# A change to a kernel

A Trainium2 kernel in raw Bass. Each change is traced through the code before it is run; then its result is given, and at the end why.

## The inputs

From the reference program:

~~~python
D_MODEL = 2048
BATCH = 1
SEQ = 256
DEPTH = 1
PLE_DIM = 256
D_MIX = D_MODEL
MLSTM_HEADS = 4
MLSTM_HEAD_DIM = (D_MIX // 2) // MLSTM_HEADS
MLSTM_WIDTH = MLSTM_HEADS * MLSTM_HEAD_DIM
MLSTM_CHUNK = 64
FOX_HEADS = 8
FOX_HEAD_DIM = (D_MIX - MLSTM_WIDTH) // FOX_HEADS
FOX_WIDTH = FOX_HEADS * FOX_HEAD_DIM
FOX_BLOCK = 128
D_FF = ((8 * D_MODEL // 3 + 255) // 256) * 256
CONV_WIDTH = 3
EPS = 1e-6
IN_SIZES = (MLSTM_WIDTH, MLSTM_WIDTH, MLSTM_WIDTH, MLSTM_WIDTH, MLSTM_HEADS, MLSTM_HEADS,
            FOX_WIDTH, FOX_WIDTH, FOX_WIDTH, FOX_HEADS)
IN_TOTAL = sum(IN_SIZES)
CHUNK = 64
LEFT_CHUNKS = 8
BAND = LEFT_CHUNKS + 1
N_HEADS = 16
HEAD_DIM = 64
ATTN_WIDTH = N_HEADS * HEAD_DIM
MAX_REL = 128
POOL_WINDOWS = (2, 4, 8, 16)
N_POOL_GROUPS = len(POOL_WINDOWS)
POOL_WIDTH = D_MODEL // 2
POOL_GROUP = POOL_WIDTH // N_POOL_GROUPS
IN_WIDTH = 3 * ATTN_WIDTH + POOL_WIDTH + 2 * D_MODEL
D_FF_2 = ((8 * D_MODEL + 3 * 256 - 1) // (3 * 256)) * 256
def setup_inputs(seed=0):
    out = dict(first_inputs(seed))
    for name, value in second_inputs(seed + 1).items():
        if name != "x":
            out[name + "_2"] = value
    return out
def setup_inputs(seed=0):
    import zlib
    import numpy as np
    out = dict(_drawn_inputs(seed))
    spreads = {}
    factors = {'mlstm_out_g': 6.953,
     'fox_q_g': 8.0,
     'fox_k_g': 8.0,
     'ffn_norm_g': 3.861,
     'conv_b': 5.473,
     'ple_norm_g': 64.0,
     'norm_mix_2': 7.353,
     'rel_bias_2': 30.205,
     'pool_scale_2': 21.942,
     'norm_ffn_2': 22.087,
     'norm_final_2': 7.413}
    for name, (base, spread) in spreads.items():
        noise = np.random.default_rng([zlib.crc32(name.encode()), seed]).standard_normal(out[name].shape)
        drawn = base * np.exp(spread * noise) if base else spread * noise
        out[name] = __import__('jax').numpy.asarray(drawn.astype(out[name].dtype))
    for name, factor in factors.items():
        out[name] = (out[name] * factor).astype(out[name].dtype)
    return out
~~~

## The kernel

This version passes the check below. Parts that the changes do not touch are left out, as marked.

~~~python
from contextlib import ExitStack
import concourse.bass as bass
from concourse import mybir
F32 = mybir.dt.float32
F32R = mybir.dt.float32r
ALU = mybir.AluOpType
ACT = mybir.ActivationFunctionType
AX = mybir.AxisListType
ds = bass.ds
P = 128
SLOTS = 4
KS = 2
# ... lines 13 to 15 left out
def sandwich_kernel(nc, A, out, bias_scratch):
    S, D = A["x"].shape[1:]
    T = S // P
    KD = D // P
    NB = D // W
    MH, FH = A["mlstm_gate_bias"].shape[1] // 2, A["fox_f_bias"].shape[1]
    MW = A["mlstm_out_g"].shape[1]
    MD = MW // MH
    FD = A["fox_q_g"].shape[1]
    FF = A["w_down"].shape[1]
    KF = FF // P
    PLE = A["p"].shape[3]
    AH, RB = A["rel_bias_2"].shape[1:]
    G = A["pool_w_2"].shape[1]
    PG = A["pool_w_2"].shape[2]
    AW = A["w_branch_a_2"].shape[1]
# ... lines 32 to 34 left out
    POOL_WINDOWS = [2 ** (g + 1) for g in range(G)]
    NG = 2 * MH + FH
    assert (S, D, MH, MD, FH, FD) == (256, 2048, 4, 256, 8, 128) and FF % W == 0 and KF % KS == 0 and NB == 4
    assert PLE == KS * P and AD == 64 and MAXREL == P and PG == 2 * P and G * PG == D // 2
    def rows(w, c0, k0, n):
        return w[k0 * P:(k0 + n) * P, ds(c0, W)].rearrange("(k p) c -> p k c", p=P)
    w_in, w_out, w_up, w_down = A["w_in"][0], A["w_out"][0], A["w_up"][0], A["w_down"][0]
    w_gate, w_proj = A["w_ple_gate"][0], A["w_ple_proj"][0]
    w_in2, w_a2, w_b2, w_out2 = A["w_in_2"][0], A["w_branch_a_2"][0], A["w_branch_b_2"][0], A["w_out_2"][0]
    w_gu2, w_dn2 = A["w_gate_up_2"][0], A["w_down_2"][0]
    FOX0 = 4 * MW + 2 * MH
    def mlstm_rows(h, which, k):
        v = w_in[k * P:(k + 1) * P, 2 * MW * which:2 * MW * (which + 1)]
        return v.rearrange("p (j h c) -> p h j c", j=2, h=MH)[:, ds(h, 1)].rearrange("p o j c -> p (o j) c")
    def fox_rows(h, k):
        v = w_in[k * P:(k + 1) * P, FOX0:FOX0 + 3 * FH * FD]
        return v.rearrange("p (j h c) -> p h j c", j=3, h=FH)[:, ds(h, 1)].rearrange("p o j c -> p (o j) c")
    def rel_rows(b, k):
# ... lines 53 to 59 stand in the diff
        "up": (FF // W, 16, 1, (FF // W,) * 4),
        "down": (NB // 2, KF, 1, (NB, NB, 1, 0)),
        "proj": (NB // 2, 2, 1, (0, 0, 0, 0)),
        "gate": (NB // 2, 16, 1, (NB, NB, 0, 0)),
        "rel": (AH // 4, 16, 2, (AH, AH, AH, AH // 2 + G)),
# ... lines 65 to 67 left out
        "down2": (NB // 2, KF, 1, (0, 0, 0, 0)),
    }
    STAGE0, PAIR0, LAND0, DMAS = {}, {}, {}, {}
    USE0 = [{}, {}, {}, {}]
    stage = pair = land = 0
    use = [0, 0, 0, 0]
    for name, (pairs, stages, dmas, uses) in PHASES.items():
        STAGE0[name], PAIR0[name], LAND0[name], DMAS[name] = stage, pair, land, dmas
        for b in range(4):
            USE0[b][name] = use[b]
# ... lines 78 to 80 left out
    T1, T2, X1, X2 = range(4)
    class Window:
        def __init__(self, phase, i, first, stages, par, width=W, pair=None):
            self.i, self.first, self.n, self.par, self.width = i, first, stages, par, width
# ... lines 85 to 90 left out
        def slot(self, j):
            return (self.first + j) % SLOTS
        def stages_to(self, j):
            return self.i * self.per + (self.stage0 + self.first + j + 1)
        def landed(self, j):
            per_turn = 16 * self.dmas
            return self.i * (per_turn * self.per // SLOTS) + (self.land0 + per_turn * ((self.first + j) // SLOTS + 1))
# ... lines 98 to 112 left out
    with ExitStack() as ctx:
        def sb(name, shape, dt=F32, where=ctx):
            return where.enter_context(nc.sbuf_tensor(name, shape, dt))
        def sem(name):
            return ctx.enter_context(nc.semaphore(name))
# ... lines 118 to 123 left out
        xt_hi = sb("xt_hi", [P, KD, S], F32R)
        xt_lo = sb("xt_lo", [P, KD, S], F32R)
        sq_out = sb("sq_out", [P, W])
        ident = sb("ident", [P, P])
        anti = sb("anti", [P, P])
        ones = sb("ones", [P, S])
        gains = sb("gains", [P, 5 * KD + 2 * (MW // P) + 2])
        convs = sb("convs", [P, 4 * KF])
# ... lines 132 to 142 left out
        g_mix, g_ffn, g_ple, g_mix2, g_ffn2 = (KD * n for n in range(5))
# ... lines 144 to 147 left out
        NGAIN = g_fk + 1
        def group(tensors, where):
            return [sb(name, shape, dt, where) for name, shape, dt in tensors]
        with ExitStack() as start:
            gain_rows, conv_rows, bias_ext = group([
# ... lines 153 to 164 left out
        with ExitStack() as second:
# ... lines 166 to 168 left out
            mt_hi, mt_lo, s_s, rqt_s, rkt_s, rp_s, rpt_s, dt_s, pw = group([
                ("mt_hi", [P, KD, S], F32R), ("mt_lo", [P, KD, S], F32R),
                ("s_s", [P, 2, T, W], F32), ("rqt_s", [P, S], F32), ("rkt_s", [P, S], F32),
                ("rp_s", [P, 2, S + P], F32), ("rpt_s", [P, 2, S + P], F32),
                ("dt_s", [P, 2, S], F32), ("pw", [P, 2, PG], F32)], second)
        (yt_hi, yt_lo, wg_raw, wg_hi, wg_lo, bias_bc, gl, lsx, crow, cols, em, diag_m, diag_f, mask_m, mask_f,
         qk_s, v_s, so_s, qt_s, kt_s, dw_s, pt_s, y_s, f_s, fqk_s, fsq_s, fqt_s, fkt_s, fg_s, fp_s, fpt_s) = group([
            ("yt_hi", [P, KD, S], F32R), ("yt_lo", [P, KD, S], F32R),
            ("wg_raw", [P, KD, NG], F32), ("wg_hi", [P, KD, NG], F32R), ("wg_lo", [P, KD, NG], F32R),
            ("bias_bc", [P, NG], F32), ("gl", [P, T, NG], F32), ("lsx", [P, 8, T, MH + FH], F32),
            ("crow", [8, 6, S], F32), ("cols", [P, T, NG], F32), ("em", [P, T, MH], F32),
            ("diag_m", [MH, MH, S], F32), ("diag_f", [FH, FH, S], F32),
# ... lines 181 to 183 left out
            ("pt_s", [P, S + P], F32), ("y_s", [P, T, MD], F32),
            ("f_s", [P, 2, T, 3 * FD], F32), ("fqk_s", [P, T, 2 * FD], F32), ("fsq_s", [P, T, 2 * FD], F32),
            ("fqt_s", [P, S], F32), ("fkt_s", [P, S], F32), ("fg_s", [P, S + P], F32),
            ("fp_s", [P, S + P], F32), ("fpt_s", [P, S + P], F32)], ctx)
        acc = [[ctx.enter_context(nc.psum_tensor(f"acc{par}{t}", [P, W], F32)) for t in range(T)] for par in range(2)]
        bank = [ctx.enter_context(nc.psum_tensor(name, [P, W], F32)) for name in ("T1", "T2", "X1", "X2")]
        raw_landed = [sem(f"raw_landed{s}") for s in range(SLOTS)]
        hi_made = sem("hi_made")
        lo_made = sem("lo_made")
        stage_used = sem("stage_used")
        acc_read = [sem(f"acc_read{par}") for par in range(2)]
        bank_read = [sem(f"bank_read{b}") for b in range(4)]
        glu_hi = sem("glu_hi")
        slot_waited = sem("slot_waited")
        x_landed = [sem(f"x_landed{n}") for n in range(NB)]
        square_done = sem("square_done")
        meansq_done = sem("meansq_done")
        meansq_eps = sem("meansq_eps")
        rstd_done = sem("rstd_done")
        res_turned = sem("res_turned")
# ... lines 204 to 217 stand in the diff
        m_turned, m_kt, m_scored, m_decay, m_weight, m_probs = (sem(n) for n in (
            "m_turned", "m_kt", "m_scored", "m_decay", "m_weight", "m_probs"))
        m_qt, m_so, m_num, m_nd, m_dmax, m_den, m_rden, m_sq, m_eps, m_rs, m_comb, m_y, m_yturned, m_yhi = (sem(n) for n in (
            "m_qt", "m_so", "m_num", "m_nd", "m_dmax", "m_den", "m_rden", "m_sq", "m_eps", "m_rs", "m_comb", "m_y",
            "m_yturned", "m_yhi"))
        f_sq, f_ss, f_eps, f_rs, f_norm, f_turned, f_qt, f_scored, f_bias, f_logit, f_max, f_nmax, f_exp, f_rinv, f_probs, \
            f_pturned, f_out, f_yhi = (sem(n) for n in (
                "f_sq", "f_ss", "f_eps", "f_rs", "f_norm", "f_turned", "f_qt", "f_scored", "f_bias", "f_logit", "f_max",
                "f_nmax", "f_exp", "f_rinv", "f_probs", "f_pturned", "f_out", "f_yhi"))
        a_turned, g_turned, conv_step, hid_act, hid_hi, hid_lo = (sem(n) for n in (
            "a_turned", "g_turned", "conv_step", "hid_act", "hid_hi", "hid_lo"))
        p_landed, p_turned, p_hi, pp_made, gated, res_done = (sem(n) for n in (
            "p_landed", "p_turned", "p_hi", "pp_made", "gated", "res_done"))
        btile_landed, btile_made, pw_landed = sem("btile_landed"), sem("btile_made"), sem("pw_landed")
        r_turned, r_qt, r_pooled, r_scored, r_max, r_nmax, r_exp, r_rinv, r_probs, r_pturned, r_out, r_yhi, \
            y_pool, y_phi, r_vused = (sem(n) for n in (
                "r_turned", "r_qt", "r_pooled", "r_scored", "r_max", "r_nmax", "r_exp", "r_rinv", "r_probs", "r_pturned",
                "r_out", "r_yhi", "y_pool", "y_phi", "r_vused"))
        b_scaled, merged_made = sem("b_scaled"), sem("merged_made")
        gfin_landed, out_made, stored = sem("gfin_landed"), sem("out_made"), sem("stored")
# ... lines 238 to 243 left out
        def _(sp):
            for n in range(NB):
                sp.dma_start(xres[:, :, n * W:(n + 1) * W],
                             A["x"][0][:, n * W:(n + 1) * W].rearrange("(t p) c -> p t c", p=P)).then_inc(x_landed[n], 16)
# ... lines 248 to 317 left out
        def _(act):
            def hi(w, after={}):
                for j in range(w.n):
# ... lines 321 to 323 left out
                    act.activation(whi[:, s, :, 0:w.width], raw[:, s, :, 0:w.width], ACT.Copy).then_inc(hi_made, 1)
                    for piece in after.get(j, []):
                        piece()
            def square(phase, n, ready, count):
                norm = NORM[phase]
                act.wait_ge(ready, count)
                for t in range(T):
                    reached(act, square_done, T * (NB * norm + n) + t)
                    act.activation(sq_out[:], xres[:, t, n * W:(n + 1) * W], ACT.Square,
                                   accum_out=sumsq[:, norm, t, n:n + 1]).then_inc(square_done, 1)
            def split(phase, n, dst, gain):
                r = RES0[phase] + n
                for kk in range(4):
                    act.wait_ge(res_turned, 2 * r + 1 + kk // 2)
                    k = 4 * n + kk
# ... lines 339 to 374 stand in the diff
                act.wait_ge(stage_used, w.end())
                act.activation(qk_s[:, 0, :], acc[0][0][:], ACT.Copy, scale=rstd[:, 0, 0:1]).then_inc(acc_read[0], 1)
            def m_copy_qt(h):
                act.wait_ge(m_turned, 2 * h + 1)
                act.activation(qt_s[:, :, :].rearrange("p a b -> p (a b)"), bank[T1][:], ACT.Copy).then_inc(bank_read[T1], 1)
            def m_exp(h):
                act.wait_ge(bank_read[X2], USE0[X2]["mlstm"] + h + 1)
                act.activation(dw_s[:, 0:S], dw_s[:, 0:S], ACT.Exp, bias=cols[:, 0, ds(h, 1)]).then_inc(m_weight, 1)
                act.activation(dw_s[:, S:S + P], dw_s[:, S:S + P], ACT.Exp, bias=cols[:, 1, ds(h, 1)]).then_inc(m_weight, 1)
# ... lines 384 to 392 left out
                    act.activation(sq_out[:, 0:MD], bank[T1][:, t * MD:(t + 1) * MD], ACT.Square,
                                   scale=M_RDEN[:, t:t + 1], accum_out=M_MS[:, t:t + 1]).then_inc(m_sq, 1)
            def m_split(h):
                act.wait_ge(m_yturned, h + 1)
# ... lines 397 to 414 stand in the diff
                act.wait_ge(stage_used, w.end())
                act.activation(f_s[:, w.par, 0, :], acc[w.par][0][:, 0:3 * FD], ACT.Copy,
                               scale=rstd[:, 0, 0:1]).then_inc(acc_read[w.par], 1)
            def f_copy_qt(b):
                act.wait_ge(f_turned, b + 1)
                act.activation(fqt_s[:], bank[T1][:, 0:S], ACT.Copy, scale=gains[:, g_fq:g_fq + 1]).then_inc(f_qt, 1)
                act.activation(fkt_s[:], bank[T1][:, S:2 * S], ACT.Copy, scale=gains[:, g_fk:g_fk + 1]).then_inc(bank_read[T1], 1)
# ... lines 422 to 426 left out
            def f_copy_pt(b):
                act.wait_ge(f_pturned, b + 1)
                act.activation(fpt_s[:], bank[T2][:, 0:S + P], ACT.Copy).then_inc(bank_read[T2], 1)
            def f_split(b):
                act.wait_ge(f_out, b + 1)
                act.activation(yt_hi[:, ds(b + MW // P, 1), :].rearrange("p o c -> p (o c)"), bank[X2][:, 0:S], ACT.Copy).then_inc(f_yhi, 1)
# ... lines 433 to 439 left out
            _, m_last = pair_windows("mlstm", MH - 1)
# ... lines 441 to 445 left out
            with act.Fori(1, FH // 2) as i:
# ... lines 447 to 470 left out
            def ffn_gelu(i):
                act.wait_ge(bank_read[T2], USE0[T2]["up"] + i + 1)
                act.activation(hid[:], hid[:], ACT.Gelu).then_inc(hid_act, 1)
            def ffn_split(i):
                act.wait_ge(bank_read[X2], USE0[X2]["up"] + i + 1)
                act.activation(ht_hi[:, ds(4 * i, 4), :], hid[:], ACT.Copy).then_inc(hid_hi, 1)
            def glu_split(i):
                for half_ in range(2):
                    act.wait_ge(a_turned, 2 * (FF // W + i) + 1 + half_)
                    act.activation(ht_hi[:, ds(4 * i + 2 * half_, 2), :].rearrange("p a b -> p (a b)"), bank[T1 + half_][:],
                                   ACT.Copy).then_inc(glu_hi, 1)
# ... lines 482 to 494 left out
            def p_split():
                act.wait_ge(p_turned, 1)
                act.activation(pt_hi[:].rearrange("p a b -> p (a b)"), bank[X1][:], ACT.Copy).then_inc(p_hi, 1)
# ... lines 498 to 505 left out
            def pp_evac(n):
                w = proj_windows()[n]
                act.wait_ge(stage_used, w.end())
                act.activation(pp[:, 0, n * W:(n + 1) * W], acc[w.par][0][:], ACT.Copy).then_inc(acc_read[w.par], 1)
# ... lines 510 to 534 left out
            def r_copy_qt(b):
                act.wait_ge(r_turned, b + 1)
                act.activation(rqt_s[:], bank[T1][:, 0:S], ACT.Copy, scale=AD ** -0.5).then_inc(r_qt, 1)
                act.activation(rkt_s[:], bank[T1][:, S:2 * S], ACT.Copy).then_inc(bank_read[T1], 1)
# ... lines 539 to 546 left out
            def r_copy_pt(b):
                act.wait_ge(r_pturned, 2 * b + 1)
                act.activation(rpt_s[:, 0, :], bank[T1][:, 0:S + P], ACT.Copy).then_inc(bank_read[T1], 1)
            def r_split(b):
                act.wait_ge(r_out, b + 1)
                act.activation(xt_hi[:, ds(b, 1), :].rearrange("p o c -> p (o c)"), bank[X1][:, 0:S], ACT.Copy).then_inc(r_yhi, 1)
            def pool_split(g):
                act.wait_ge(y_pool, g + 1)
                for e in range(2):
                    act.activation(xt_hi[:, ds(2 * g + (AW // P + e), 1), :].rearrange("p o c -> p (o c)"), bank[X2][:, e * S:(e + 1) * S],
                                   ACT.Copy, scale=gains[:, ds(2 * g + (g_pool + e), 1)]).then_inc(y_phi, 1)
# ... lines 558 to 602 left out
            act.dma_start(gfin[:], A["norm_final_2"].rearrange("(o c) -> o c", o=1).partition_broadcast(P).rearrange("p o c -> p (o c)")).then_inc(gfin_landed, 16)
            for n in range(1, NB):
                hi(ws[n], {3: [lambda: square("down2", n - 1, acc_read[ws[n - 1].par], 2 * ws[n - 1].block + 2)]})
            square("down2", NB - 1, acc_read[ws[-1].par], 2 * ws[-1].block + 2)
        @block.vector
        def _(dve):
            def lo(w, after={}):
                for j in range(w.n):
                    s = w.slot(j)
                    dve.wait_ge(hi_made, w.stages_to(j))
                    dve.tensor_tensor(wlo[:, s, :, 0:w.width], raw[:, s, :, 0:w.width],
                                      whi[:, s, :, 0:w.width].bitcast(F32), ALU.subtract).then_inc(lo_made, 1)
# ... lines 615 to 618 left out
            def split(phase, n, dst_hi, dst_lo, gain):
                r = RES0[phase] + n
                for kk in range(4):
                    dve.wait_ge(split_hi, 4 * r + 2 * (kk // 2) + 2)
                    k = 4 * n + kk
                    src = bank[kk // 2][:, (kk % 2) * S:(kk % 2 + 1) * S]
                    high = flat(dst_hi[:, ds(k, 1), :]).bitcast(F32)
                    low = flat(dst_lo[:, ds(k, 1), :])
                    scale = 1.0 if gain is None else gains[:, gain + k:gain + k + 1]
                    done = dve.scalar_tensor_tensor(low, src, scale, high, ALU.mult, ALU.subtract)
                    if kk % 2:
                        done.then_inc(bank_read[kk // 2], 1)
            def add(n, w):
                dve.wait_ge(stage_used, w.end())
                for t in range(T):
                    x = xres[:, t, n * W:(n + 1) * W]
                    dve.tensor_tensor(x, acc[w.par][t][:], x, ALU.add).then_inc(acc_read[w.par], 1)
            def mean(phase):
# ... lines 637 to 647 stand in the diff
                instruction.then_inc(logit_step, 1)
                dve.wait_ge(logit_step, step[0])
            FG = slice(MH, NG)
            def logits():
                dve.wait_ge(logits_made, 1)
                dve.wait_ge(rstd_done, 1)
                dve.wait_ge(bias_landed, 32)
                for t in range(T):
# ... lines 656 to 662 stand in the diff
                dve.wait_ge(logit_exp, 1)
                logit(dve.tensor_scalar(lsx[:, 3], lsx[:, 2], 2.0, None, ALU.add))
                logit(dve.reciprocal(lsx[:, 4], lsx[:, 3]))
                logit(dve.tensor_tensor(lsx[:, 5], lsx[:, 2], lsx[:, 4], ALU.mult))
                logit(dve.tensor_tensor(lsx[:, 6], lsx[:, 5], lsx[:, 5], ALU.mult))
# ... lines 668 to 673 left out
            def row_scans():
                dve.wait_ge(rows_turned, 1)
                dve.wait_ge(const_made, N_CONST)
                one = ones[0:MH, :]
                dve.tensor_tensor_scan(crow[0:MH, 0], one, bank[X1][0:MH, S:2 * S], 0.0, ALU.mult, ALU.add).then_inc(row_step, 1)
                dve.tensor_tensor_scan(crow[0:FH, 4], ones[0:FH, :], bank[X2][0:FH, 0:S], 0.0, ALU.mult, ALU.add)\
# ... lines 680 to 686 stand in the diff
                dve.tensor_scalar(crow[0:FH, 5], crow[0:FH, 4], -1.0, None, ALU.mult).then_inc(row_step, 1)
                dve.wait_ge(row_step, 4)
                dve.tensor_scalar(crow[0:MH, 2], crow[0:MH, 2], -1.0, None, ALU.mult).then_inc(row_step, 1)
            def col_copy():
                dve.wait_ge(cols_turned, 1)
                dve.tensor_copy(cols[:, :, :].rearrange("p t c -> p (t c)"), bank[X1][:, 0:T * NG]).then_inc(bank_read[X1], 1)
            def m_evac_qk(w):
                dve.wait_ge(stage_used, w.end())
                dve.tensor_scalar(qk_s[:, 1, :], acc[0][1][:], rstd[:, 0, 1:2], None, ALU.mult).then_inc(acc_read[0], 1)
# ... lines 696 to 699 left out
            def m_log_decay(h):
                dve.wait_ge(m_scored, 2 * h + 1)
                dve.tensor_tensor(dw_s[:], bank[X2][:, 0:S + P], mask_m[:], ALU.add).then_inc(bank_read[X2], 1)
# ... lines 703 to 712 left out
            def m_denominator(h):
# ... lines 714 to 717 left out
                dve.wait_ge(bank_read[T2], USE0[T2]["mlstm"] + 3 * h + 2)
# ... lines 719 to 724 left out
            def m_output(h):
# ... lines 726 to 728 left out
                for t in range(T):
                    done = dve.scalar_tensor_tensor(y_s[:, t, :], bank[T1][:, t * MD:(t + 1) * MD], M_COMB[:, t:t + 1],
                                                    so_s[:, t, :], ALU.mult, ALU.mult)
                done.then_inc(bank_read[T1], 1)
            def m_split(h):
                dve.wait_ge(m_yhi, 2 * h + 2)
                for d in range(2):
                    done = dve.scalar_tensor_tensor(
                        flat(yt_lo[:, ds(2 * h + d, 1), :]), bank[T2][:, d * S:(d + 1) * S],
                        gains[:, ds(2 * h + (g_mlstm + d), 1)],
                        flat(yt_hi[:, ds(2 * h + d, 1), :]).bitcast(F32), ALU.mult, ALU.subtract)
                done.then_inc(bank_read[T2], 1)
            def mlstm(h, first):
# ... lines 742 to 748 stand in the diff
                    after_a = {0: [lambda: m_weights(prev)], 3: [lambda: m_evac_v(prev, pb)],
                               5: [lambda: m_denominator(prev)], 7: [lambda: m_mean(prev)]}
                    after_b[0] = [lambda: m_output(prev)]
# ... lines 752 to 757 stand in the diff
            def f_evac(b, w):
                dve.wait_ge(stage_used, w.end())
                dve.tensor_scalar(f_s[:, w.par, 1, :], acc[w.par][1][:, 0:3 * FD], rstd[:, 0, 1:2], None, ALU.mult)\
                    .then_inc(acc_read[w.par], 1)
            def f_sums(b):
                dve.wait_ge(f_sq, b + 1)
                dve.tensor_reduce(F_SS, fsq_s[:].rearrange("p t (j d) -> p (t j) d", d=FD), AX.X, ALU.add).then_inc(f_ss, 1)
                dve.wait_ge(f_ss, b + 1)
                dve.tensor_scalar(F_SS, F_SS, 1.0 / FD, EPS, ALU.mult, ALU.add).then_inc(f_eps, 1)
            def f_row_bias(b):
                dve.wait_ge(f_scored, 2 * b + 1)
                dve.scalar_tensor_tensor(fg_s[:, 0:P], bank[X2][:, 0:P], cols[:, 0, ds(b + 2 * MH, 1)], mask_f[:, 0:P],
                                         ALU.add, ALU.add)
                dve.scalar_tensor_tensor(fg_s[:, P:P + S], bank[X2][:, 0:S], cols[:, 1, ds(b + 2 * MH, 1)], mask_f[:, P:P + S],
                                         ALU.add, ALU.add).then_inc(bank_read[X2], 1)
            def f_logits(b):
                dve.wait_ge(f_scored, 2 * b + 2)
                dve.wait_ge(bank_read[X2], USE0[X2]["fox"] + 2 * b + 1)
                dve.scalar_tensor_tensor(fg_s[:], bank[X1][:, 0:S + P], FD ** -0.5, fg_s[:], ALU.mult, ALU.add)\
                    .then_inc(bank_read[X1], 1)
                dve.wait_ge(bank_read[X1], USE0[X1]["fox"] + b + 1)
# ... lines 779 to 788 left out
            def f_split(b):
                dve.wait_ge(f_yhi, b + 1)
                dve.tensor_tensor(flat(yt_lo[:, ds(b + MW // P, 1), :]), bank[X2][:, 0:S],
                                  flat(yt_hi[:, ds(b + MW // P, 1), :]).bitcast(F32), ALU.subtract).then_inc(bank_read[X2], 1)
# ... lines 793 to 889 left out
            def p_split():
                dve.wait_ge(p_hi, 1)
                dve.tensor_tensor(pt_lo[:].rearrange("p a b -> p (a b)"), bank[X1][:],
                                  pt_hi[:].rearrange("p a b -> p (a b)").bitcast(F32), ALU.subtract).then_inc(bank_read[X1], 1)
# ... lines 894 to 945 left out
            def r_normalise(b, use):
                dve.wait_ge(bank_read[X2], USE0[X2]["rel"] + use + 1)
# ... lines 948 to 957 left out
            def r_split(b):
                dve.wait_ge(r_yhi, b + 1)
                dve.tensor_tensor(flat(xt_lo[:, ds(b, 1), :]), bank[X1][:, 0:S],
                                  flat(xt_hi[:, ds(b, 1), :]).bitcast(F32), ALU.subtract).then_inc(bank_read[X1], 1)
            def pool_split(g):
# ... lines 963 to 968 left out
                done.then_inc(bank_read[X2], 1)
# ... lines 970 to 1037 left out
        def _(pe):
            def free(b, phase, n):
                reached(pe, bank_read[b], USE0[b][phase] + n)
            def multiply(w, high, low, k0=0, before={}, after={}):
                reached(pe, acc_read[w.par], 2 * w.block)
                for j in range(w.n):
                    for piece in before.get(j, []):
                        piece()
                    s = w.slot(j)
                    pe.wait_ge(lo_made, w.stages_to(j))
                    for kk in range(KS):
                        k = k0 + KS * j + kk
                        for t in range(T):
                            out_ = acc[w.par][t][:, 0:w.width]
                            h_, l_ = high[:, k, t * P:(t + 1) * P], low[:, k, t * P:(t + 1) * P]
                            wh_, wl_ = whi[:, s, kk, 0:w.width], wlo[:, s, kk, 0:w.width]
                            pe.matmul(out_, h_, wh_, start=(j == 0 and kk == 0), stop=False)
                            pe.matmul(out_, h_, wl_, start=False, stop=False)
                            done = pe.matmul(out_, l_, wh_, start=False, stop=(j == w.n - 1 and kk == KS - 1))
                    done.then_inc(stage_used, 1)
                    for piece in after.get(j, []):
                        piece()
            def turn(src, phase, n, ready, count):
                if ready is not None:
                    pe.wait_ge(ready, count)
                for half_ in range(2):
                    free(half_, phase, n)
                    for kk in range(2):
                        for t in range(T):
                            c = (2 * half_ + kk) * P
                            done = pe.transpose(bank[half_][:, kk * S + t * P:kk * S + (t + 1) * P], src(t, c), ident[:])
                    done.then_inc(res_turned, 1)
            def split_ready(phase, n):
# ... lines 1071 to 1100 stand in the diff
                    done = pe.transpose(bank[X2][0:FH, t * P:(t + 1) * P], gl[:, t, 2 * MH:NG], ident[:])
# ... lines 1102 to 1108 stand in the diff
                        done = pe.transpose(bank[X1][:, t * NG + c:t * NG + c + n], crow[0:n, row, tok], ident[0:n, 0:n])
                done.then_inc(cols_turned, 1)
            def m_turn(h, w):
                pe.wait_ge(acc_read[0], 2 * w.block + 2)
                for j in range(2):
                    free(T1 + j, "mlstm", (2 + j) * h)
                    for d in range(2):
                        for t in range(T):
                            c = j * MD + d * P
                            done = pe.transpose(bank[T1 + j][:, d * S + t * P:d * S + (t + 1) * P], qk_s[:, t, c:c + P], ident[:])
                    done.then_inc(m_turned, 1)
            def m_scores(h):
                free(X2, "mlstm", h)
# ... lines 1122 to 1125 left out
                pe.matmul(bank[X2][:, 0:S], ones[0:MH, 0:P], row, start=True, stop=True)
                pe.matmul(bank[X2][:, S:S + P], ones[0:MH, 0:P], row1, start=True, stop=True).then_inc(m_scored, 1)
                pe.wait_ge(bank_read[T1], USE0[T1]["mlstm"] + 2 * h + 1)
                pe.wait_ge(bank_read[T2], USE0[T2]["mlstm"] + 3 * h + 1)
                free(X1, "mlstm", h)
# ... lines 1131 to 1135 left out
            def m_numerator(h):
                pe.wait_ge(bank_read[X1], USE0[X1]["mlstm"] + h + 1)
                pe.wait_ge(acc_read[1], 2 * (PAIR0["mlstm"] + h) + 2)
                free(T1, "mlstm", 2 * h + 1)
                free(T2, "mlstm", 3 * h + 1)
# ... lines 1141 to 1146 left out
            def m_out_turn(h):
                pe.wait_ge(bank_read[T1], USE0[T1]["mlstm"] + 2 * h + 2)
                free(T2, "mlstm", 3 * h + 2)
                for d in range(2):
                    for t in range(T):
                        done = pe.transpose(bank[T2][:, d * S + t * P:d * S + (t + 1) * P], y_s[:, t, d * P:(d + 1) * P], ident[:])
                done.then_inc(m_yturned, 1)
# ... lines 1154 to 1166 stand in the diff
                mlstm(h, False)
            def f_turn(b):
                pe.wait_ge(f_norm, b + 1)
                free(T1, "fox", b)
                for j in range(2):
                    for t in range(T):
                        done = pe.transpose(bank[T1][:, j * S + t * P:j * S + (t + 1) * P], fqk_s[:, t, j * FD:(j + 1) * FD], ident[:])
                done.then_inc(f_turned, 1)
                free(X2, "fox", 2 * b)
                pe.matmul(bank[X2][:, 0:S], ones[0:FH, 0:P], diag_f[:, ds(b, 1), :].rearrange("p o c -> p (o c)"),
                          start=True, stop=True).then_inc(f_scored, 1)
            def f_scores(b):
                pe.wait_ge(bank_read[T1], USE0[T1]["fox"] + b + 1)
                free(X1, "fox", b)
                pe.matmul(bank[X1][:, 0:P], fqt_s[:, 0:P], fkt_s[:, 0:P], start=True, stop=True)
                pe.matmul(bank[X1][:, P:P + S], fqt_s[:, P:S], fkt_s[:], start=True, stop=True).then_inc(f_scored, 1)
            def f_weights_turn(b):
                pe.wait_ge(f_probs, b + 1)
                free(T2, "fox", b)
                for n in range(3):
                    done = pe.transpose(bank[T2][:, n * P:(n + 1) * P], fp_s[:, n * P:(n + 1) * P], ident[:])
                done.then_inc(f_pturned, 1)
            def f_output(b, par):
                pe.wait_ge(bank_read[T2], USE0[T2]["fox"] + b + 1)
                free(X2, "fox", 2 * b + 1)
                pe.matmul(bank[X2][:, 0:S], f_s[:, par, 0, 2 * FD:3 * FD], fpt_s[:, 0:S], start=True, stop=False)
                pe.matmul(bank[X2][:, P:S], f_s[:, par, 1, 2 * FD:3 * FD], fpt_s[:, S:S + P], start=False, stop=True)\
# ... lines 1194 to 1201 left out
            multiply(w0, xt_hi, xt_lo, after={2: [lambda: m_numerator(MH - 1)]})
# ... lines 1203 to 1212 left out
            multiply(ws[0], yt_hi, yt_lo,
                     before={6: [lambda: pe.wait_ge(bank_read[X2], USE0[X2]["fox"] + 2 * FH - 2)],
                             7: [lambda: pe.wait_ge(bank_read[X2], USE0[X2]["fox"] + 2 * FH)]},
# ... lines 1216 to 1246 left out
            def hidden_then_down(up, down, turned, w_last, extra={}):
# ... lines 1248 to 1252 left out
                multiply(ws[0], ht_hi, ht_lo, after=ffn_tail(up, FF // W - 1),
                         before={KF // KS - 2: [lambda: pe.wait_ge(*split_)]})
# ... lines 1255 to 1268 left out
            pe.wait_ge(bank_read[X1], USE0[X1]["down"] + 1)
# ... lines 1270 to 1293 left out
            def r_scores(b, par, use):
                pe.wait_ge(bank_read[T1], USE0[T1]["rel"] + 2 * b + 1)
# ... lines 1296 to 1312 left out
            def r_output(b, par):
                pe.wait_ge(bank_read[T1], USE0[T1]["rel"] + 2 * b + 2)
                pe.wait_ge(bank_read[T2], USE0[T2]["rel"] + 2 * b + 2)
# ... lines 1316 to 1322 left out
            def pool_output(g):
                pe.wait_ge(pw_landed, g * 16 + 16)
                pe.wait_ge(bank_read[T2], USE0[T2]["rel"] + 4 * g + 3)
# ... lines 1326 to 1356 left out
            def mixers_split():
                pe.wait_ge(bank_read[X1], USE0[X1]["rel"] + 2 * last + 2)
                pe.wait_ge(bank_read[X2], USE0[X2]["rel"] + 3 * G)
# ... lines 1360 to 1369 left out
        def _(pool):
# ... lines 1371 to 1393 left out
            pool.dma_start(bias_ext[:, 0:RB], A["rel_bias_2"][0]).then_inc(ext_landed, 16)
# ... lines 1395 to 1426 left out
            pool.dma_start(p_s[:], A["p"][0, 0].rearrange("(t p) c -> p t c", p=P)).then_inc(p_landed, 16)
# ... lines 1428 to 1438 left out
            pool.wait_ge(band_set, 1 + 2 * G)
# ... lines 1440 to 1442 left out
            pool.wait_ge(band_set, 1 + 4 * G)
# ... lines 1444 to 1456 left out
            def pool_weights(g):
                pool.dma_start(pw[:], A["pool_w_2"][0, ds(g, 1)].rearrange("o (k p) e -> p (o k) e", p=P)).then_inc(pw_landed, 16)
# ... lines 1459 to 1492 left out
~~~

## The check

Each version is built for the chip and then run in the instruction-level simulator with its race detector on. The run must end, and the outputs must be finite and agree with the reference within bounds. A version can fail by a data race, a semaphore race, a deadlock, NaN or inf, wrong values, a read of memory that it has not written, or a refusal by the build. The simulator fills memory that was never written with NaN and refuses most reads of bytes that still belong to an earlier tile. The race detector takes semaphore waits and drains, with what follows from them, as order. Queue order serves between TensorE's matmuls and transposes, except in the row-tile case below; on another engine it does not order a compute instruction's write after an earlier compute instruction's read, whatever the distance. It also counts as data races, when nothing orders them, two engines on one PSUM bank and 32-partition quadrant, reads included; two matmuls from different row tiles of one tiling mode into one bank and quadrant; and two Pool instructions in which different Q7 cores both read or both write the same 16 partitions, the cores being counted from each operand's start partition. A wait on an engine's compute instruction covers its earlier compute instructions. Most reads of SBUF or PSUM bytes last written under another tensor's name are refused, padding included.

## Change 1, to the kernel above

~~~diff
--- before.py
+++ after.py
@@ -53,7 +53,7 @@
         v = w_in2[k * P:(k + 1) * P, 0:4 * AW]
         return v.rearrange("p (j b c) -> p b j c", j=4, c=P)[:, ds(b, 1)].rearrange("p o j c -> p (o j) c")
     PHASES = {
-        "init": (0, 0, 1, (NB, NB, 3, 2)),
+        "init": (0, 0, 1, (NB, NB, 4, 3)),
         "mlstm": (MH, 16, 2, (2 * MH, 3 * MH, MH, MH)),
         "fox": (FH // 2, 16, 2, (FH, FH, FH, 2 * FH)),
         "out": (NB // 2, 16, 1, (NB, NB, 0, 0)),
@@ -204,14 +204,15 @@
         split_hi = sem("split_hi")
         gains_landed, convs_landed, gate_w_landed, bias_landed = (sem(n) for n in (
             "gains_landed", "convs_landed", "gate_w_landed", "bias_landed"))
-        const_made, gain_made = sem("const_made"), sem("gain_made")
+        const_made = sem("const_made")
+        mix_gain_landed, mix_gain_turned = sem("mix_gain_landed"), sem("mix_gain_turned")
         const_cleared = sem("const_cleared")
         band_set, band_made = sem("band_set"), sem("band_made")
         N_CONST = 6
         N_LOGIT = 17
         gains_turned = sem("gains_turned")
         gate_w_hi, gate_w_lo = sem("gate_w_hi"), sem("gate_w_lo")
-        logits_made, logit_step, logit_exp = sem("logits_made"), sem("logit_step"), sem("logit_exp")
+        gates_made, logits_made, logit_step, logit_exp = sem("gates_made"), sem("logits_made"), sem("logit_step"), sem("logit_exp")
         rows_turned, row_step, cols_turned = sem("rows_turned"), sem("row_step"), sem("cols_turned")
         em_made, diag_made = sem("em_made"), sem("diag_made")
         ext_landed, ext_made, ext_stored = sem("ext_landed"), sem("ext_made"), sem("ext_stored")
@@ -339,36 +340,42 @@
                     scale = 1.0 if gain is None else gains[:, gain + k:gain + k + 1]
                     act.activation(dst[:, ds(k, 1), :].rearrange("p o c -> p (o c)"), bank[kk // 2][:, (kk % 2) * S:(kk % 2 + 1) * S], ACT.Copy,
                                    scale=scale).then_inc(split_hi, 1)
-            col = 0
-            for name, nrows in (("mix_norm_g", KD), ("ffn_norm_g", KD), ("ple_norm_g", KD), ("norm_mix_2", KD),
-                                ("norm_ffn_2", KD), ("mlstm_out_g", MW // P), ("pool_scale_2", G * PG // P),
-                                ("fox_q_g", 1), ("fox_k_g", 1)):
+            gain_params = (("mix_norm_g", KD), ("ffn_norm_g", KD), ("ple_norm_g", KD), ("norm_mix_2", KD),
+                           ("norm_ffn_2", KD), ("mlstm_out_g", MW // P), ("pool_scale_2", G * PG // P),
+                           ("fox_q_g", 1), ("fox_k_g", 1))
+            act.dma_start(gain_rows[0:KD, :], A["mix_norm_g"].rearrange("o (k p) -> (o k) p", p=P)).then_inc(mix_gain_landed, 16)
+            w_in_k = w_in.rearrange("(k p) c -> p k c", p=P)
+            act.dma_start(wg_raw[:, :, 0:2 * MH], w_in_k[:, :, 4 * MW:FOX0]).then_inc(gate_w_landed, 16)
+            act.dma_start(wg_raw[:, :, 2 * MH:NG], w_in_k[:, :, FOX0 + 3 * FH * FD:]).then_inc(gate_w_landed, 16)
+            act.wait_ge(mix_gain_turned, 1)
+            act.activation(gains[:, 0:KD], bank[X1][:, 0:KD], ACT.Copy).then_inc(bank_read[X1], 1)
+            act.wait_ge(bank_read[X1], 1)
+            col = KD
+            for name, nrows in gain_params[1:]:
                 act.dma_start(gain_rows[col:col + nrows, :], A[name].rearrange("o (k p) -> (o k) p", p=P)).then_inc(gains_landed, 16)
                 col += nrows
+            act.dma_start(bias_bc[:, 0:2 * MH], A["mlstm_gate_bias"].partition_broadcast(P).rearrange("p o c -> p (o c)")).then_inc(bias_landed, 16)
+            act.dma_start(bias_bc[:, 2 * MH:NG], A["fox_f_bias"].partition_broadcast(P).rearrange("p o c -> p (o c)")).then_inc(bias_landed, 16)
             for tap in range(3):
                 act.dma_start(conv_rows[KF * (tap % 2):KF * (tap % 2 + 1), tap // 2, :],
                               A["conv_w"][0][tap:tap + 1, :].rearrange("o (k p) -> (o k) p", p=P)).then_inc(convs_landed, 16)
             act.dma_start(conv_rows[KF:2 * KF, 1, :], A["conv_b"].rearrange("o (k p) -> (o k) p", p=P)).then_inc(convs_landed, 16)
-            w_in_k = w_in.rearrange("(k p) c -> p k c", p=P)
-            act.dma_start(wg_raw[:, :, 0:2 * MH], w_in_k[:, :, 4 * MW:FOX0]).then_inc(gate_w_landed, 16)
-            act.dma_start(wg_raw[:, :, 2 * MH:NG], w_in_k[:, :, FOX0 + 3 * FH * FD:]).then_inc(gate_w_landed, 16)
-            act.dma_start(bias_bc[:, 0:2 * MH], A["mlstm_gate_bias"].partition_broadcast(P).rearrange("p o c -> p (o c)")).then_inc(bias_landed, 16)
-            act.dma_start(bias_bc[:, 2 * MH:NG], A["fox_f_bias"].partition_broadcast(P).rearrange("p o c -> p (o c)")).then_inc(bias_landed, 16)
-            act.wait_ge(gains_turned, 1)
-            act.activation(gains[:, 0:NGAIN], bank[X1][:, 0:NGAIN], ACT.Copy).then_inc(gain_made, 1)
-            act.activation(convs[:, :], bank[X1][:, P:P + 4 * KF], ACT.Copy).then_inc(bank_read[X1], 1)
-            act.wait_ge(gain_made, 1)
-            for n in range(NB):
-                split("init", n, xt_hi, g_mix)
-            for n in range(NB):
-                square("init", n, x_landed[n], 16)
-            act.wait_ge(gate_w_landed, 32)
-            act.activation(wg_hi[:], wg_raw[:], ACT.Copy).then_inc(gate_w_hi, 1)
+            def first_square(n):
+                return lambda: square("init", n, x_landed[n], 16)
+            def first_split(n):
+                return lambda: split("init", n, xt_hi, g_mix)
+            def gate_w_split():
+                act.wait_ge(gate_w_landed, 32)
+                act.activation(wg_hi[:], wg_raw[:], ACT.Copy).then_inc(gate_w_hi, 1)
+            def gains_copy():
+                act.wait_ge(gains_turned, 1)
+                act.activation(gains[:, KD:NGAIN], bank[X1][:, KD:NGAIN], ACT.Copy)
+                act.activation(convs[:, :], bank[X1][:, P:P + 4 * KF], ACT.Copy).then_inc(bank_read[X1], 1)
             def logits_exp():
                 act.wait_ge(logit_step, 2)
                 act.activation(lsx[:, 2], lsx[:, 1], ACT.Exp, scale=-1.0).then_inc(logit_exp, 1)
             def em_exp():
-                act.wait_ge(bank_read[X1], USE0[X1]["init"] + 3)
+                act.wait_ge(bank_read[X1], USE0[X1]["init"] + 4)
                 act.activation(em[:, :, :], cols[:, :, MH:2 * MH], ACT.Exp, scale=-1.0).then_inc(em_made, 1)
             def m_evac_qk(w):
                 act.wait_ge(rstd_done, 1)
@@ -397,18 +404,22 @@
                 for d in range(2):
                     act.activation(yt_hi[:, ds(2 * h + d, 1), :].rearrange("p o c -> p (o c)"), bank[T2][:, d * S:(d + 1) * S], ACT.Copy,
                                    scale=gains[:, ds(2 * h + (g_mlstm + d), 1)]).then_inc(m_yhi, 1)
-            def mlstm(h, first, early={}):
+            def mlstm(h, first, early={}, early_b={}):
                 a, b = pair_windows("mlstm", h)
                 prev = None if first else h - 1
                 after_a = dict(early)
-                after_b = {3: [lambda: m_evac_qk(a)], 5: [lambda: m_copy_qt(h)], 7: [lambda: m_exp(h)]}
+                after_b = {**early_b, ** {3: [lambda: m_evac_qk(a)], 5: [lambda: m_copy_qt(h)], 7: [lambda: m_exp(h)]}}
                 if not first:
                     pa, pb = pair_windows("mlstm", prev)
                     after_a = {3: [lambda: m_gate(prev, pb)], 6: [lambda: m_squares(prev)]}
                     after_b[2] = [lambda: m_split(prev)]
                 hi(a, after_a)
                 hi(b, after_b)
-            mlstm(0, True, {2: [logits_exp], 7: [em_exp]})
+            first_split(0)()
+            mlstm(0, True, {0: [first_split(1)], 1: [first_split(2), gate_w_split], 2: [first_split(3)],
+                            3: [first_square(0), first_square(1)], 4: [first_square(2), first_square(3)],
+                            7: [gains_copy]},
+                  {1: [logits_exp], 6: [em_exp]})
             with act.Fori(1, MH) as h:
                 mlstm(h, False)
             def f_evac(b, w):
@@ -637,11 +648,14 @@
                 norm = NORM[phase]
                 dve.wait_ge(square_done, T * NB * (norm + 1))
                 dve.tensor_reduce(meansq[:, norm, :], sumsq[:, norm, :, :], AX.X, ALU.add).then_inc(meansq_done, 1)
-            for n in range(NB):
-                split("init", n, xt_hi, xt_lo, g_mix)
-            mean("init")
-            dve.wait_ge(gate_w_hi, 1)
-            dve.tensor_tensor(wg_lo[:], wg_raw[:], wg_hi[:].bitcast(F32), ALU.subtract).then_inc(gate_w_lo, 1)
+            def first_split(n):
+                return lambda: split("init", n, xt_hi, xt_lo, g_mix)
+            def gate_w_split():
+                dve.wait_ge(gate_w_hi, 1)
+                dve.tensor_tensor(wg_lo[:], wg_raw[:], wg_hi[:].bitcast(F32), ALU.subtract).then_inc(gate_w_lo, 1)
+            def gate_copy():
+                dve.wait_ge(gates_made, 1)
+                dve.tensor_copy(y_s[0:NG, 0, 0:S], bank[X2][0:NG, 0:S]).then_inc(bank_read[X2], 1)
             step = [0]
             def logit(instruction):
                 step[0] += 1
@@ -656,7 +670,7 @@
                     done = dve.scalar_tensor_tensor(gl[:, t, :], bank[X2][:, NG * t:NG * (t + 1)], rstd[:, 0, t:t + 1],
                                                     bias_bc[:], ALU.mult, ALU.add)
                 done.then_inc(bank_read[X2], 1)
-                dve.wait_ge(bank_read[X2], 1)
+                dve.wait_ge(bank_read[X2], 2)
                 logit(dve.tensor_scalar(lsx[:, 0], gl[:, :, FG], -1.0, None, ALU.mult))
                 logit(dve.tensor_tensor(lsx[:, 1], lsx[:, 0], gl[:, :, FG], ALU.max))
             def log_sigmoid():
@@ -680,7 +694,7 @@
                     .then_inc(bank_read[X2], 1)
                 dve.wait_ge(row_step, 1)
                 dve.tensor_tensor(crow[0:MH, 1], bank[X1][0:MH, 0:S], crow[0:MH, 0], ALU.subtract).then_inc(bank_read[X1], 1)
-                dve.wait_ge(bank_read[X1], 2)
+                dve.wait_ge(bank_read[X1], 3)
                 dve.tensor_tensor_scan(crow[0:MH, 2], one, crow[0:MH, 1], 0.0, ALU.mult, ALU.max).then_inc(row_step, 1)
                 dve.wait_ge(row_step, 2)
                 dve.tensor_tensor(crow[0:MH, 3], crow[0:MH, 2], crow[0:MH, 0], ALU.add).then_inc(row_step, 1)
@@ -742,7 +756,12 @@
                 a, b = pair_windows("mlstm", h)
                 after_b = {3: [lambda: m_evac_qk(a)], 5: [lambda: m_copy_kt(h)], 7: [lambda: m_log_decay(h)]}
                 if first:
-                    after_a = {1: [logits], 2: [log_sigmoid], 4: [row_scans], 6: [col_copy]}
+                    after_a = {0: [first_split(1)], 1: [first_split(2), gate_w_split], 2: [first_split(3)],
+                               5: [lambda: mean("init")], 7: [gate_copy]}
+                    after_b[0] = [logits]
+                    after_b[1] = [log_sigmoid]
+                    after_b[2] = [row_scans]
+                    after_b[5].append(col_copy)
                 else:
                     prev = h - 1
                     pa, pb = pair_windows("mlstm", prev)
@@ -752,6 +771,7 @@
                     after_b[2] = [lambda: m_split(prev)]
                 lo(a, after_a)
                 lo(b, after_b)
+            first_split(0)()
             mlstm(0, True)
             with dve.Fori(1, MH) as h:
                 mlstm(h, False)
@@ -1071,30 +1091,37 @@
                 return lambda: pe.wait_ge(bank_read[T2], USE0[T2][phase] + n + 1)
             def of_x(n):
                 return lambda t, c: xres[:, t, n * W + c:n * W + c + P]
+            def first_turn(n):
+                return lambda: turn(of_x(n), "init", n, x_landed[n], 16)
             pe.wait_ge(const_made, N_CONST)
-            pe.wait_ge(gains_landed, 16 * 9)
-            pe.transpose(bank[X1][:, 0:NGAIN], gain_rows[0:NGAIN, :], ident[0:NGAIN, 0:NGAIN])
-            pe.wait_ge(convs_landed, 16 * 4)
-            for r in range(2):
-                done = pe.transpose(bank[X1][:, P + r * 2 * KF:P + (r + 1) * 2 * KF], conv_rows[:, r, :],
-                                    ident[0:2 * KF, 0:2 * KF])
-            done.then_inc(gains_turned, 1)
-            for n in range(NB):
-                turn(of_x(n), "init", n, x_landed[n], 16)
-            split_ready("init", NB - 1)()
-            pe.wait_ge(gate_w_lo, 1)
-            for t in range(T):
+            pe.wait_ge(mix_gain_landed, 16)
+            pe.transpose(bank[X1][:, 0:KD], gain_rows[0:KD, :], ident[0:KD, 0:KD]).then_inc(mix_gain_turned, 1)
+            def gains_turn():
+                pe.wait_ge(gains_landed, 16 * 8)
+                pe.wait_ge(convs_landed, 16 * 4)
+                free(X1, "init", 1)
+                pe.transpose(bank[X1][:, 0:NGAIN], gain_rows[0:NGAIN, :], ident[0:NGAIN, 0:NGAIN])
+                for r in range(2):
+                    done = pe.transpose(bank[X1][:, P + r * 2 * KF:P + (r + 1) * 2 * KF], conv_rows[:, r, :],
+                                        ident[0:2 * KF, 0:2 * KF])
+                done.then_inc(gains_turned, 1)
+            def gate_products():
+                pe.wait_ge(gate_w_lo, 1)
                 for k in range(KD):
-                    h_, l_ = xt_hi[:, k, t * P:(t + 1) * P], xt_lo[:, k, t * P:(t + 1) * P]
-                    out_ = bank[X2][:, t * NG:(t + 1) * NG]
-                    pe.matmul(out_, h_, wg_hi[:, k, :], start=(k == 0), stop=False)
-                    pe.matmul(out_, h_, wg_lo[:, k, :], start=False, stop=False)
-                    done = pe.matmul(out_, l_, wg_hi[:, k, :], start=False, stop=(k == KD - 1))
-            done.then_inc(logits_made, 1)
+                    out_ = bank[X2][0:NG, 0:S]
+                    pe.matmul(out_, wg_hi[:, k, :], xt_hi[:, k, :], start=(k == 0), stop=False)
+                    pe.matmul(out_, wg_lo[:, k, :], xt_hi[:, k, :], start=False, stop=False)
+                    done = pe.matmul(out_, wg_hi[:, k, :], xt_lo[:, k, :], start=False, stop=(k == KD - 1))
+                done.then_inc(gates_made, 1)
+            def gates_turn():
+                free(X2, "init", 1)
+                for t in range(T):
+                    done = pe.transpose(bank[X2][:, t * NG:(t + 1) * NG], y_s[0:NG, 0, t * P:(t + 1) * P], ident[0:NG, 0:NG])
+                done.then_inc(logits_made, 1)
             def rows_turn():
                 pe.wait_ge(logit_step, N_LOGIT)
-                free(X1, "init", 1)
-                free(X2, "init", 1)
+                free(X1, "init", 2)
+                free(X2, "init", 2)
                 for t in range(T):
                     pe.transpose(bank[X1][0:MH, t * P:(t + 1) * P], gl[:, t, 0:MH], ident[:])
                     pe.transpose(bank[X1][0:MH, S + t * P:S + (t + 1) * P], gl[:, t, MH:2 * MH], ident[:])
@@ -1102,7 +1129,7 @@
                 done.then_inc(rows_turned, 1)
             def cols_turn():
                 pe.wait_ge(row_step, 5)
-                free(X1, "init", 2)
+                free(X1, "init", 3)
                 for t in range(T):
                     tok = slice(t * P, (t + 1) * P)
                     for row, n, c in ((1, MH, 0), (3, MH, MH), (4, FH, 2 * MH)):
@@ -1154,13 +1181,18 @@
             def mlstm(h, first):
                 a, b = pair_windows("mlstm", h)
                 after_b = {2: [lambda: m_turn(h, a)], 4: [lambda: m_scores(h)]}
+                before = {}
                 if first:
-                    after_a = {2: [rows_turn], 4: [cols_turn]}
+                    before = {0: [first_turn(0), first_turn(1)], 2: [first_turn(2)], 3: [first_turn(3)],
+                              6: [split_ready("init", NB - 1), gate_products, gains_turn]}
+                    after_a = {7: [gates_turn]}
+                    after_b[0] = [rows_turn]
+                    after_b[2].append(cols_turn)
                 else:
                     prev = h - 1
                     after_a = {2: [lambda: m_numerator(prev)]}
                     after_b[0] = [lambda: m_out_turn(prev)]
-                multiply(a, xt_hi, xt_lo, after=after_a)
+                multiply(a, xt_hi, xt_lo, before=before, after=after_a)
                 multiply(b, xt_hi, xt_lo, after=after_b)
             mlstm(0, True)
             with pe.Fori(1, MH) as h:
~~~

### Trace

1. Hunks in order.
   - `PHASES["init"]` moves X1 and X2 uses from 3, 2 to 4, 3.
   - `gain_made` goes. `mix_gain_landed`, `mix_gain_turned` and `gates_made` come.
   - ACT: the mix gain is loaded and copied alone, the DMAs are reordered, and splits, squares, the gate-weight split and `gains_copy` move into `mlstm(0)`. `em_exp` waits +4.
   - ACT `mlstm` takes `early_b`.
   - DVE: splits move into `mlstm(0)`; `gate_copy` is new, from X2 to `y_s`. `logits` waits 2 and `row_scans` waits X1 at 3. The `first` lists change.
   - PE: turns, `gate_products`, `gains_turn` and `gates_turn` go into `before`/`after`, with `free` counts raised.

2. Do the new bank counts add up?
   - X1: the ACT mix copy gives 1, the `gains_copy` convs line 2, `row_scans` 3, `col_copy` 4. The table says 4.
   - X2: `gate_copy` gives 1, `logits` 2, the `crow` row 4 scan 3. The table says 3.
   - Users: `free(X1, "init", 1)` in `gains_turn`, 2 in `rows_turn`, 3 in `cols_turn`; `free(X2, "init", 1)` in `gates_turn`, 2 in `rows_turn`.
   - DVE waits 2 on X2 and 3 on X1, and ACT waits `USE0 + 4`. Each count names the last reader before the next writer.
   - X1 is incremented by ACT and then DVE, but DVE's increment follows `rows_turned`, which follows PE's wait for 2. No wait can be met by another increment.

3. Is the mix gain ready before the splits read it? PE waits `const_made` and `mix_gain_landed`, then transposes `gain_rows[0:KD]` (16 rows) to X1 columns 0:16. ACT copies them and runs `act.wait_ge(bank_read[X1], 1)` before any split. DVE's split waits `split_hi`, which ACT increments later. Covered. The later write `gains[:, KD:NGAIN]` touches other columns.

4. PE reads of `xt_hi` and `xt_lo`, stage by stage. Stage j uses k = 2j and 2j+1.
   - j=0: PE runs `turn(0)`, then `turn(1)`, whose `free(half_, "init", 1)` needs DVE split 0. That split needs ACT split 0, which runs before `mlstm`. DVE split 0 precedes lo stage 0, so `lo_made` 1 covers k=0..3.
   - Split 1 follows lo 0, so `lo_made` for j=1 covers k=4..7, used at j=2 and 3.
   - j=2: `turn(2)` needs bank count 2, which is split 1. Split 2 follows lo 1 and precedes lo 2, so j=2's wait covers k=8..11.
   - j=3: `turn(3)` needs split 2. Split 3 follows lo 2 and precedes lo 3, so k=12..15 are ready for j=6 and 7.
   No stage is read early.

5. Can those waits lock? ACT runs split 0, hi 0, split 1, hi 1, split 2, gate split, hi 2, split 3, hi 3. Split 2 needs `turn(2)`, issued before PE's wait on stage 2. PE reaches it once stages 0 and 1 are done, which need only hi/lo 0 and 1. ACT has issued hi 1 before split 2, and DVE has issued lo 1 before its split 2. Split 3 likewise needs `turn(3)` before j=3, after stage 2, whose hi and lo precede split 3. The four slots hold stages 0..3 with no reuse. It advances.

6. Banks T1 and T2: DVE waits `split_hi` at `4 * r + 2 * (kk // 2) + 2`, after both ACT reads of that bank. PE rewrites only after `bank_read`. No shared moment on one bank.

7. Gate path. ACT waits `gate_w_landed` 32 and makes `wg_hi`; DVE makes `wg_lo`. PE before j=6 waits T2 at 4, then `gate_w_lo`. Output X2[0:16, 0:256] is 1 KiB, one bank. Stationary [128, 16] and moving [128, 256] are both F32R. `start` is set only at k=0, and the interleaved accumulator lives in another bank. The terms hi·hi, lo·hi and hi·lo match the removed ones with the roles exchanged.
   `gate_copy` writes `y_s[0:NG, 0, 0:S]`, 16 partitions by 256 of MD=256, in bounds. `gates_turn` waits X2 at 1 and transposes [16, 128] with `ident[0:NG, 0:NG]` to [128, 16] at column 16t. That is the layout `logits` reads, `NG * t:NG * (t + 1)`.

8. Does `y_s` collide? `m_output(0)` rewrites it in the loop from h=1, after DVE has waited `logits_made`, so PE's reads are finished. Address sharing with the `start` group cannot be fully settled, because lines 153 to 164 are left out. The printed list opens with `gain_rows`, while `y_s` comes behind 32 KiB of `yt_hi` and `yt_lo` and more. Nothing printed shows an overlap.

9. `gain_rows` and `conv_rows` are now read later. Could `yt_hi`, perhaps at their address, be written first? Its first write is ACT `m_split` at h=1, after `m_yturned`, which PE issues after `gains_turn`. The order holds. `gains_turn` waits 16·8 for eight DMAs and 16·4 for conv rows, and the ninth was waited through `mix_gain_landed`. It writes X1 columns 0:98 and 128:304, within 512.

10. `gains_copy` after ACT stage 7 waits `gains_turned`, issued by PE before j=6. hi 6 and 7 need only the slots of stages 2 and 3. The first consumer of the upper gains, `m_split`, follows PE's X1 wait of 2 through `m_yturned`, and the convs instruction carrying that increment covers the gains copy before it. The removed `gain_made` wait leaves no printed waiter behind.

11. Squares: ACT issues eight after stages 3 and 4. DVE `mean` after stage 5 waits 8. hi 4 needs PE stage 0, done. The producer of `rstd_done` lies in left-out lines; its inputs come in the same order relative to logits as before.

12. Window b, slots reused at distance 4.
   - PE `gates_turn` after a7 needs DVE `gate_copy` after lo a7, which needs `gates_made` from before a6. Met.
   - After b0 PE waits `logit_step` 17. DVE `logits` runs after lo b0 and `log_sigmoid` after lo b1, needing ACT `logits_exp` after hi b1. hi b1 needs PE stage a5. Met.
   - DVE `row_scans` after lo b2 needs `rows_turned`; hi b2 needs a6. Met.
   - PE after b2: `m_turn` needs `acc_read[0]` 2 from the b3 evacuations. hi b3 needs a7, and DVE is past `row_scans`. Met. Then `cols_turn` needs `row_step` 5 and X1 at 3.
   - PE after b4: `m_scores` waits X1 at 4. `col_copy` follows lo b5, whose hi needs b1, and `m_copy_kt` before it needs only `m_turned`. Met.
   - ACT `em_exp` after hi b6 (slot needs b2) waits `col_copy`. `m_exp` after b7 needs `m_log_decay`, fed by `m_scores`. Met.

13. The dictionaries: `early_b` keys 1 and 6 do not clash with 3, 5, 7, and key 7 in `early` stands alone. On PE `after_b[2].append` comes after the key exists, and the same holds for DVE's key 5. A net gain of two semaphores is small against the 256 on the core, of which some are reserved.

14. Row tiles: the short-K transposes and the K=128 work in X1 and X2 all start at partition 0, and each changeover in those banks is fenced by a `free`. No unordered pair results.

15. Weighing: no printed line yields a fault. The riskiest new access is PE's read of `xt_lo` while later splits are still running. It is closed by `pe.wait_ge(lo_made, w.stages_to(j))` behind DVE's earlier split. The remaining doubt is the left-out Pool order and the addresses in lines 153 to 164. The forecast is a pass.

Verdict before the run: it passes the check (chance of passing: 84 in 100).

### Result

The version passed the check.

## Why change 1 passed

A near version deadlocked:

~~~text
DeadlockException: Deadlock detected!
simulate(): machine quiescent with 52 timeline(s) still parked — deadlock:
  core 0 I-15047: parked on SemWait { wait: SyncWait { sync_type: semaphore, id: 120, ant_name: Some("meansq_done"), wait_mode: sem_ge_imm, wait_value: Some(1), wait_reg: None }, receive_overhead_ns: 35 }
  core 0 I-2501: parked on SemWait { wait: SyncWait { sync_type: semaphore, id: 123, ant_name: Some("res_turned"), wait_mode: sem_ge_imm, wait_value: Some(7), wait_reg: None }, receive_overhead_ns: 8 }
[cut]
~~~

From that version to this one:

~~~diff
--- before.py
+++ after.py
@@ -1184,5 +1184,5 @@
                 before = {}
                 if first:
-                    before = {0: [first_turn(0), first_turn(1)], 2: [first_turn(2)], 4: [first_turn(3)],
+                    before = {0: [first_turn(0), first_turn(1)], 2: [first_turn(2)], 3: [first_turn(3)],
                               6: [split_ready("init", NB - 1), gate_products, gains_turn]}
                     after_a = {7: [gates_turn]}
~~~

The place most easily broken is the interleave of the last of the four init turns with the weight stages. ACT issues split 3 after hi stage 2 (`2: [first_split(3)]`), and its first wait is `res_turned` at `2 * r + 1 + kk // 2`, which is 7 for r=3. DVE runs its own split 3 between lo 2 and lo 3, waiting on `split_hi` from ACT. So `lo_made` for stage 3 cannot come until PE has issued turn 3. In the passing version `3: [first_turn(3)]` sits in `before`, ahead of stage 3's `pe.wait_ge(lo_made, w.stages_to(j))`. It needs split 2, which hangs on turn 2 and on stages already served.

The near version put that turn at key 4. PE then waited at stage 3 for lo 3, DVE for ACT's split 3, and ACT for `res_turned` 7, which only the unissued turn 3 raises. The message shows exactly `res_turned` with `wait_value: Some(7)`. The parked `meansq_done` wait for 1 is likely a consequence: DVE's `mean("init")` comes after lo 5. Its waiter is not printed.

The deciding rule is in the code: each engine issues its own list in order, so a wait placed ahead of what feeds it never ends. The message shows the `res_turned` link of the cycle; its other lines are cut, so the PE and DVE links are read from the code.

On a chip. No chip run of this version is shown, and a pass in the simulator leaves that open.

The trace in hindsight. The forecast was right. Step 5 decided it: it placed turn 3 "before j=3, after stage 2" and saw that split 3 needs it, which is the very order that the near version breaks. Recounted: turn 3 raises `res_turned` to 7 and 8, and the X1 uses are 4 and the X2 uses 3, as step 2 says. Step 8 left the addresses of the `start` group open, and step 11 left the producer of `rstd_done` open, both on left-out lines. The pass settles both for the simulator. Step 15's doubt about the left-out Pool order is settled in the same way.

To carry over. When prologue work is interleaved with a staged pipeline on several engines, check for each stage that the producer's piece is issued before the producer's own wait on a stage that the consumers make only after that piece. One stage key too late is enough to close a cycle.
